# Gated delta-rule and gated-convolution hybrid layer for prompt and sample sequences

A Trainium2 kernel in Tile, and a series of changes to it. Each change is traced through the code, then its result is given.

The first phase walks groups of blocks, with the sample and the first 256-row prompt block in one group and each later prompt block alone, through eight `steps` of projections built from F16 high and low halves accumulated in PSUM. For each group `gates`, `decays`, `stage1`, `rnorms` and `subst` prepare the delta-rule chunks, and `finish` runs `merge`, `rec_a` and `rec_b` for the previous group during the next group's first four steps, and for the last group after the loop. The second phase closes pools `pe` and `pl`, reloads spilled tensors from DRAM, runs the gated convolution per 512-row block, and multiplies by `w_out` with a final normalization. TensorE does matmuls and transposes, ScalarE the table functions and copies, VectorE and GpSimd the elementwise work. Tile derives every semaphore from tile accesses and hands out the slots of each tag in the order of first writes.

## The inputs

The reference program's inputs, by name, type and shape:

~~~text
x_prompt: float32 [1, 4096, 1024]
x_sample: float32 [1, 32, 1024]
cache_conv_a: float32 [1, 1, 2, 512]
cache_conv_qkv: float32 [1, 1, 3, 1536]
state_gdn: float32 [1, 1, 4, 128, 128]
ln_pre: float32 [1, 1024]
w_in: float32 [1, 1024, 4104]
conv_a_w: float32 [1, 3, 512]
conv_qkv_w: float32 [1, 4, 1536]
a_log: float32 [1, 4]
dt_bias: float32 [1, 4]
gdn_norm_w: float32 [1, 128]
w_out: float32 [1, 1024, 1024]
ln_post: float32 [1, 1024]
~~~

## The kernel

This version passes the check below.

~~~python
import math
from contextlib import ExitStack
import concourse.bass as bass
import concourse.tile as tile
from concourse import mybir
from concourse._compat import with_exitstack
from concourse.masks import make_identity
F16 = mybir.dt.float16
BF16 = mybir.dt.bfloat16
F32 = mybir.dt.float32
I32 = mybir.dt.int32
AF = mybir.ActivationFunctionType
ALU = mybir.AluOpType
PSUM = bass.MemoryType.PSUM
DRAM = bass.MemoryType.DRAM
P = 128
D = 1024
KT = D // P
NH = 4
NB1 = 256
NB2 = 512
EPS = 1e-6
HS = 10
WS = 14
EXP_MASK = 0x7F800000
BIT = 1 << 23
def bc(ap, axis, n):
    shape = list(ap.shape)
    shape.insert(axis, n)
    return ap.unsqueeze(axis).to_broadcast(shape)
@with_exitstack
def hybrid_kernel(
    ctx: ExitStack,
    tc: tile.TileContext,
    x_prompt, x_sample, cache_conv_a, cache_conv_qkv, state_gdn, ln_pre, w_in,
    conv_a_w, conv_qkv_w, a_log, dt_bias, gdn_norm_w, w_out, ln_post,
    y_prompt, y_sample, nca_p, ncq_p, ngd_p, nca_s, ncq_s, ngd_s,
):
    nc = tc.nc
    V, G, A, T = nc.vector, nc.gpsimd, nc.scalar, nc.tensor
    SEQ = x_prompt.shape[1]
    NS = x_sample.shape[1]
    dma = nc.sync.dma_start
    x_p, x_s = x_prompt[0], x_sample[0]
    w_in, w_out = w_in[0], w_out[0]
    cp = ctx.enter_context(tc.tile_pool(name="cp", bufs=1))
    wp = ctx.enter_context(tc.tile_pool(name="wp", bufs=1))
    dp = ctx.enter_context(tc.tile_pool(name="dp", bufs=1, space=DRAM))
    def const(shape, dtype, name):
        return cp.tile(shape, dtype, tag=name, name=name)
    ident = const([P, P], F32, "ident")
    make_identity(nc, ident)
    tri = const([P, P], BF16, "tri")
    G.memset(tri, 1.0)
    G.affine_select(out=tri, in_=tri, pattern=[[1, P]], compare_op=ALU.is_ge, fill=0.0,
                    base=0, channel_multiplier=-1)
    rev = const([P, P], BF16, "rev")
    V.tensor_scalar(rev, tri, -1.0, 1.0, ALU.mult, ALU.add)
    hm = const([P, 1], F32, "hm")
    V.memset(hm[0:64], 1.0)
    V.memset(hm[64:128], 0.0)
    ctr = const([P, P + 1], BF16, "ctr")
    V.tensor_scalar(ctr[:, 0:P], tri, hm, None, ALU.subtract)
    V.tensor_scalar(ctr[:, P:P + 1], hm, -1.0, None, ALU.mult)
    ctr_s = const([NS, NS + 1], BF16, "ctrs")
    V.memset(ctr_s, 0.0)
    V.tensor_copy(ctr_s[:, 0:NS], tri[0:NS, 0:NS])
    ones16 = const([P, P], BF16, "ones16")
    V.memset(ones16, 1.0)
    one1 = const([1, 1], F32, "one1")
    V.memset(one1, 1.0)
    mneg = const([P, P], F32, "mneg")
    G.memset(mneg, 0.0)
    G.affine_select(out=mneg, in_=mneg, pattern=[[1, P]], compare_op=ALU.is_ge, fill=-1e4,
                    base=0, channel_multiplier=-1)
    lnp = const([P, KT], F32, "lnp")
    dma(lnp, ln_pre[0].rearrange("(k p) -> p k", p=P))
    nea = const([P, NH], F32, "nea")
    dma(nea, a_log[0:1, :].to_broadcast([P, NH]))
    A.activation(nea, nea, AF.Exp)
    V.tensor_scalar(nea, nea, -1.0, None, ALU.mult)
    dtb = const([P, NH], F32, "dtb")
    dma(dtb, dt_bias[0:1, :].to_broadcast([P, NH]))
    gwc = const([P, 1], F32, "gwc")
    dma(gwc, gdn_norm_w[0].rearrange("(p o) -> p o", o=1))
    usc = const([P, 32], F32, "usc")
    ug = const([P, 8], F32, "ug")
    cw = const([P, 4, 12], F32, "cw")
    ca = const([P, 3, 4], F32, "ca")
    def rsqrt(x, y, t):
        V.tensor_scalar(t.bitcast(I32), x.bitcast(I32), 1, None, ALU.logical_shift_right)
        V.tensor_scalar(y.bitcast(I32), t.bitcast(I32), -1, float(0x5F3759DF), ALU.mult, ALU.add)
        for _ in range(3):
            V.tensor_tensor(t, y, y, ALU.mult)
            V.scalar_tensor_tensor(t, t, -0.5, x, ALU.mult, ALU.mult)
            V.scalar_tensor_tensor(y, t, 1.5, y, ALU.add, ALU.mult)
    NB2P = SEQ // NB2
    hTd = [dp.tile([P, 2, KT, NB2], F16, tag=f"hTd{i}", name=f"hTd{i}") for i in range(NB2P)]
    hTd_s = dp.tile([P, 2, KT, NS], F16, tag="hTds", name="hTds")
    mgd = [dp.tile([P, NH, NB2], F32, tag=f"mgd{i}", name=f"mgd{i}") for i in range(NB2P)]
    mgd_s = dp.tile([P, NH, NS], F32, tag="mgds", name="mgds")
    wad = [dp.tile([P, 2, KT, P], F16, tag=f"wad{i}", name=f"wad{i}") for i in range(16)]
    blocks1 = [dict(s=1, n=NS, o=0, C=NS, first=True, last=True, id="s")]
    for i in range(SEQ // NB1):
        blocks1.append(dict(s=0, n=NB1, o=i * NB1, C=P, first=i == 0, last=i == SEQ // NB1 - 1, id=str(i)))
    blocks2 = [dict(s=1, n=NS, o=0, first=True, last=True, id="s")]
    for i in range(NB2P):
        blocks2.append(dict(s=0, n=NB2, o=i * NB2, first=i == 0, last=i == NB2P - 1, id=str(i)))
    def w_tile(slot, ct):
        hi = wp.tile([P, KT, P], F16, tag=f"wh{slot}", name=f"wh_{ct}")
        lo = wp.tile([P, KT, P], F16, tag=f"wl{slot}", name=f"wl_{ct}")
        return hi, lo
    W = {}
    wg = wp.tile([P, KT, 16], F16, tag="wg", name="wg")
    pp = ctx.enter_context(tc.tile_pool(name="pp", bufs=2, space=PSUM))
    def bank(tag, shape, nm):
        return pp.tile(shape, F32, tag=tag, bufs=1 if tag in "om" else 2, name=f"{tag}{nm}")
    early = ExitStack()
    late = ExitStack()
    pl = late.enter_context(tc.tile_pool(name="pl", bufs=1, side="right"))
    pe = early.enter_context(tc.tile_pool(name="pe", bufs=1, side="left"))
    def te(shape, dtype, tag, bufs=1, nm=""):
        return pe.tile(shape, dtype, tag=tag, bufs=bufs, name=f"{tag}{nm}")
    def tl(shape, dtype, tag, bufs=1, nm=""):
        return pl.tile(shape, dtype, tag=tag, bufs=bufs, name=f"{tag}{nm}")
    def prep(ct, hi, lo, c0, n, uout=None, urow_out=None):
        w = te([P, D], F32, "xt", 3, f"w{ct}").rearrange("p (k c) -> p k c", k=KT)[:, :, :n]
        dma(w, w_in[:, c0:c0 + n].rearrange("(k p) c -> p k c", p=P))
        V.tensor_tensor(w, w, bc(lnp, 2, n), ALU.mult)
        ab = te([P, D], BF16, "jb", 1, f"w{ct}").rearrange("p (k c) -> p k c", k=KT)[:, :, :n]
        A.activation(ab, w, AF.Abs)
        L = bank("g", [P, P], f"L{ct}")[:, :n]
        for k in range(KT):
            T.matmul(L, ones16, ab[:, k, :], start=k == 0, stop=k == KT - 1)
        e = te([P, P], I32, "we", 1, f"_{ct}")[:, :n]
        V.tensor_scalar(e.bitcast(F32), L, 2.0 ** -100, None, ALU.max)
        V.tensor_scalar(e, e, EXP_MASK, None, ALU.bitwise_and)
        s = te([P, P], I32, "wsc", 1, f"_{ct}")[:, :n]
        V.tensor_scalar(s, e, -1, float((254 + WS) * BIT), ALU.mult, ALU.add)
        V.tensor_tensor(w, w, bc(s.bitcast(F32), 1, KT), ALU.mult)
        A.activation(hi, w, AF.Copy)
        G.tensor_tensor(lo, w, hi, ALU.subtract)
        if urow_out is not None:
            V.tensor_scalar(urow_out.bitcast(I32), e, 1, float(-(WS + HS) * BIT), ALU.mult, ALU.add)
        else:
            u = te([1, P], I32, "wu", 1, f"_{ct}")
            V.tensor_scalar(u, e[0:1, :], 1, float(-(WS + HS) * BIT), ALU.mult, ALU.add)
            up = bank("g", [P, 1], f"u{ct}")
            T.matmul(up, u.bitcast(F32), one1, start=True, stop=True)
            V.tensor_copy(uout, up)
    order = {"exp": None, "silu": None}
    def queued(kind, fn):
        other = order["silu" if kind == "exp" else "exp"]
        if other is not None:
            with tc.issue_after(other):
                i = fn()
        else:
            i = fn()
        order[kind] = getattr(i, "ins", i)
    def xprep(b):
        n = b["n"]
        sfx = "s" if b["s"] else ""
        hi = te([P, KT, NS if b["s"] else NB1], F16, "hhi" + sfx, 1 if b["s"] else 2, b["id"])
        lo = te([P, KT, NS if b["s"] else NB1], F16, "hlo" + sfx, 1 if b["s"] else 2, b["id"])
        src = x_s if b["s"] else x_p
        for t0 in range(0, n, P):
            m = min(P, n - t0)
            nm = f"{b['id']}_{t0}"
            xt = te([P, D], F32, "xt", 3, nm)
            dma(xt[:m], src[b["o"] + t0:b["o"] + t0 + m, :])
            jb = te([P, D], BF16, "jb", 1, nm)
            ss = te([P, 3], F32, "xss", 2, nm)[:m]
            A.activation(jb[:m], xt[:m], AF.Square, accum_out=ss[:, 0:1])
            V.tensor_scalar(ss[:, 0:1], ss[:, 0:1], 2.0 ** (-2 * HS) / D, EPS * 2.0 ** (-2 * HS), ALU.mult, ALU.add)
            rsqrt(ss[:, 0:1], ss[:, 1:2], ss[:, 2:3])
            A.activation(xt[:m], xt[:m], AF.Copy, scale=ss[:, 1:2])
            for q in range(2):
                tp = bank("g", [P, 4, P], f"x{nm}_{q}")
                for k in range(4):
                    T.transpose(tp[:, k, :m], xt[:m, (4 * q + k) * P:(4 * q + k + 1) * P], ident[:m, :m])
                A.activation(hi[:, 4 * q:4 * q + 4, t0:t0 + m], tp[:, :, :m], AF.Copy)
                V.tensor_tensor(lo[:, 4 * q:4 * q + 4, t0:t0 + m], tp[:, :, :m],
                                hi[:, 4 * q:4 * q + 4, t0:t0 + m], ALU.subtract)
        if b["s"]:
            dma(hTd_s[:, 0], hi)
            dma(hTd_s[:, 1], lo)
        else:
            dst, o = hTd[b["o"] // NB2], b["o"] % NB2
            dma(dst[:, 0, :, o:o + n], hi)
            dma(dst[:, 1, :, o:o + n], lo)
        b["hi"], b["lo"] = hi, lo
    def gates(b):
        C = b["C"]
        nch = b["nch"] = b["n"] // C
        nr = nch * NH
        hi, lo = b["hi"], b["lo"]
        nm = b["id"]
        def small(shape, tag, dtype=F32, bufs=2):
            return (tl if tag in ("E3", "bl", "bls") else te)(shape, dtype, tag, bufs, nm)
        gp = bank("g", [P, 2, 16], f"gate{nm}")[:C, :nch]
        for c in range(nch):
            for k in range(KT):
                T.matmul(gp[:, c, :], hi[:, k, c * C:(c + 1) * C], wg[:, k, :], start=k == 0, stop=False)
            for k in range(KT):
                T.matmul(gp[:, c, 0:8], lo[:, k, c * C:(c + 1) * C], wg[:, k, 0:8], start=False, stop=k == KT - 1)
        g16 = small([P, 2, 16], "g16")[:C, :nch]
        V.tensor_copy(g16, gp)
        z = small([P, 2, 8], "gz")[:C, :nch]
        V.tensor_tensor(z, g16[:, :, 0:8], g16[:, :, 8:16], ALU.add)
        V.tensor_tensor(z, z, bc(ug[:C], 1, nch), ALU.mult)
        V.tensor_tensor(z[:, :, 0:4], z[:, :, 0:4], bc(dtb[:C], 1, nch), ALU.add)
        ex = small([P, 2, 8], "gex")[:C, :nch]
        V.scalar_tensor_tensor(ex[:, :, 0:4], z[:, :, 0:4], -1.0, z[:, :, 0:4], ALU.mult, ALU.min)
        V.tensor_scalar(ex[:, :, 4:8], z[:, :, 4:8], -1.0, None, ALU.mult)
        queued("exp", lambda: A.activation(ex, ex, AF.Exp))
        u = small([P, 2, 8], "gu")[:C, :nch]
        V.tensor_scalar(u, ex, 1.0, None, ALU.add)
        sp = small([P, 2, 4], "gsp")[:C, :nch]
        queued("exp", lambda: A.activation(sp, u[:, :, 0:4], AF.Ln))
        ru = small([P, 2, 8], "ru")[:C, :nch]
        V.reciprocal(ru, u)
        beta = small([P, 2, NH], "beta")[:C, :nch]
        V.tensor_copy(beta, ru[:, :, 4:8])
        V.scalar_tensor_tensor(u[:, :, 0:4], u[:, :, 0:4], 1.0, ex[:, :, 0:4], ALU.subtract, ALU.subtract)
        V.tensor_tensor(u[:, :, 0:4], u[:, :, 0:4], ru[:, :, 0:4], ALU.mult)
        V.tensor_tensor(sp, sp, u[:, :, 0:4], ALU.subtract)
        V.scalar_tensor_tensor(sp, z[:, :, 0:4], 0.0, sp, ALU.max, ALU.add)
        V.tensor_tensor(sp, sp, bc(nea[:C], 1, nch), ALU.mult)
        spf = sp.rearrange("p c h -> p (c h)")
        g3 = small([P, 3, 8], "g3", BF16)[:C, :, :nr]
        V.tensor_copy(g3[:, 0], spf)
        V.tensor_tensor(spf, spf, g3[:, 0], ALU.subtract)
        V.tensor_copy(g3[:, 1], spf)
        V.tensor_tensor(g3[:, 2], spf, g3[:, 1], ALU.subtract)
        cm = ctr if C == P else ctr_s
        cs = bank("g", [P, 512], f"cs{nm}")
        pc = cs[:C, 0:9 * nr].rearrange("p (t a e) -> p t a e", t=3, a=3)
        for t, m in enumerate((rev[:C, :C], tri[:C, :C], cm[:C, :C])):
            T.matmul(pc[:, t], m, g3, start=True, stop=True)
        prow = cs[:nr, 128:128 + C + 1]
        for a in range(3):
            T.matmul(prow, g3[:, a, :], cm[:C, :C + 1], start=a == 0, stop=a == 2)
        T.transpose(cs[:nr, 288:288 + C], beta.rearrange("p c h -> p (c h)"), ident[:C, :C])
        E3 = small([P, 4, 8], "E3", bufs=3)[:, :, :nr]
        V.tensor_reduce(E3[:C, 1:4], pc.rearrange("p t a e -> p t e a"), axis=mybir.AxisListType.X, op=ALU.add)
        row = small([8, P + 1], "row", bufs=1)[:nr, :C + 1]
        V.tensor_copy(row, prow)
        brow = small([8, P], "brow", bufs=1)[:nr, :C]
        V.tensor_copy(brow, cs[:nr, 288:288 + C])
        nb = C // 32
        gd = dp.tile([8, P + 1], F32, tag="gd", bufs=2, name=f"gd{nm}")[:nr, :C + 1]
        dma(gd, row)
        bd = dp.tile([8, P], F32, tag="bd", bufs=2, name=f"bd{nm}")[:nr, :C]
        dma(bd, brow)
        sfx = "s" if b["s"] else ""
        bl = small([P, 32], "bl" + sfx, bufs=1)
        if nr * nb < 32:
            V.memset(bl, 0.0)
        for g in range(4):
            dma(bl[32 * g:32 * g + nr * nb], bd.rearrange("r (b i) -> r b i", i=32))
        b["bl"] = bl
        b["gd"], b["E3"] = gd, E3
        E3v = E3.rearrange("p t (c h) -> p t c h", h=NH)
        b["egl"], b["ed"], b["e1"], b["beta"] = E3v[:, 0], E3v[:C, 1], E3v[:C, 2], beta
    def decays(b):
        C, nch, E3 = b["C"], b["nch"], b["E3"]
        nr = nch * NH
        sfx = "s" if b["s"] else ""
        gB = te([P, nr, C + 1], F32, "gB" + sfx, 1, b["id"])
        dma(gB, b["gd"].unsqueeze(0).to_broadcast([P, nr, C + 1]))
        V.tensor_tensor(E3[:, 0], gB[:, :, C - 1], gB[:, :, C], ALU.subtract)
        def exps():
            if C < P:
                A.activation(E3[:, 0], E3[:, 0], AF.Exp)
                return A.activation(E3[:C, 1:3], E3[:C, 1:3], AF.Exp)
            return A.activation(E3[:, 0:3], E3[:, 0:3], AF.Exp)
        queued("exp", exps)
        E = gB[:C, :, :C]
        for c in range(nch):
            for i in range(c * NH, (c + 1) * NH):
                V.scalar_tensor_tensor(E[:, i], E[:, i], E3[:C, 3, i:i + 1], mneg[:C, :C], ALU.subtract, ALU.min)
            queued("exp", lambda: A.activation(E[:, c * NH:(c + 1) * NH], E[:, c * NH:(c + 1) * NH], AF.Exp))
        b["E"] = E
    def proj(b, cts, nm):
        n = b["n"]
        pt = bank("pj", [P, 2, NB1], f"{b['id']}_{nm}")
        for i, ct in enumerate(cts):
            wh, wl = W[ct]
            for k in range(KT):
                T.matmul(pt[:, i, :n], wh[:, k, :], b["hi"][:, k, :n], start=k == 0, stop=False)
                T.matmul(pt[:, i, :n], wh[:, k, :], b["lo"][:, k, :n], start=False, stop=False)
                T.matmul(pt[:, i, :n], wl[:, k, :], b["hi"][:, k, :n], start=False, stop=k == KT - 1)
        return pt
    def qkv_pair(b, c0, dst):
        n = b["n"]
        pt = proj(b, (16 + c0, 17 + c0), f"c{c0}")
        u = te([P, 2, 3 + NB1], F32, "u", 2, f"{b['id']}_{c0}")
        V.tensor_copy(u[:, :, 0:3], b["hist"][:, c0:c0 + 2, :])
        A.activation(u[:, :, 3:3 + n], pt[:, :, :n], AF.Copy)
        V.tensor_copy(b["hist_new"][:, c0:c0 + 2, :], u[:, :, n:n + 3])
        for i in range(2):
            d = dst[:, i]
            V.tensor_scalar(d, u[:, i, 0:n], cw[:, 0, c0 + i:c0 + i + 1], None, ALU.mult)
            for j in range(1, 4):
                V.scalar_tensor_tensor(d, u[:, i, j:j + n], cw[:, j, c0 + i:c0 + i + 1], d, ALU.mult, ALU.add)
        queued("silu", lambda: A.activation(dst, dst, AF.Silu))
    def z_pair(b, c0):
        n = b["n"]
        pt = proj(b, (28 + c0, 29 + c0), f"z{c0}")
        for i in range(2):
            queued("silu", lambda: A.activation(b["zg"][:, c0 + i, :n], pt[:, i, :n], AF.Silu,
                                                scale=usc[:, 28 + c0 + i:29 + c0 + i]))
    def stage1(b, c):
        C = b["C"]
        qk = b["qk"]
        sl = slice(c * C, (c + 1) * C)
        ss = b["ss"]
        nm = f"{b['id']}_{c}"
        jk = te([P, P], BF16, "jk", 2, nm)
        for x in range(2):
            tp = bank("g", [P, NH, P], f"t{x}{nm}")
            for h in range(NH):
                T.transpose(tp[:C, h, :], qk[:, h, x, sl], ident)
            for h in range(NH):
                A.activation(jk[:C], tp[:C, h, :], AF.Square, accum_out=ss[:, c, x, h:h + 1])
            if x == 0:
                kd = tl([P, NH, P], F32, "kd", 4, nm)[:C]
                V.tensor_tensor(kd, tp[:C], bc(b["ed"][:, c], 2, P), ALU.mult)
                b["kd"].append(kd)
        M = tl([P, NH, P], F32, "M", 4, nm)[:C, :, :C]
        at = tl([P, NH, P], F32, "at", 4, nm)[:C, :, :C]
        E = b["E"][:, c * NH:(c + 1) * NH]
        for g in range(2):
            gq = bank("g", [P, 2, 2, P], f"q{g}{nm}")[:C, :, :, :C]
            for h in range(2):
                T.matmul(gq[:, h], qk[:, 2 * g + h, 0, sl], qk[:, 2 * g + h, :, sl], start=True, stop=True)
            V.tensor_tensor(M[:, 2 * g:2 * g + 2], gq[:, :, 0], E[:, 2 * g:2 * g + 2], ALU.mult)
            V.tensor_tensor(at[:, 2 * g:2 * g + 2], gq[:, :, 1], E[:, 2 * g:2 * g + 2], ALU.mult)
        b["M"].append(M)
        b["at"].append(at)
        for q in range(C // 32):
            s = slice(32 * q, 32 * q + 32)
            dma(b["lad"][c, :, q].rearrange("h j i -> j h i"), M[s, :, s])
    def rnorms(b):
        C, nch = b["C"], b["nch"]
        r = te([P, 2, 2, NH], F32, "r", 2, b["id"])[:C, :nch]
        rf = r.rearrange("p c x h -> p (c x h)")
        rt = te([P, 2, 2, NH], F32, "rt", 2, b["id"])[:C, :nch].rearrange("p c x h -> p (c x h)")
        sf = b["ss"].rearrange("p c x h -> p (c x h)")
        V.tensor_scalar(sf, sf, EPS, None, ALU.add)
        rsqrt(sf, rf, rt)
        sm = tl([P, 5, 2, NH], F32, "sm", 3, b["id"])[:C, :, :nch]
        rk, rq = r[:, :, 0], r[:, :, 1]
        br, nb_, nbe, cc, c2 = (sm[:, i] for i in range(5))
        V.tensor_tensor(br, b["beta"], rk, ALU.mult)
        V.scalar_tensor_tensor(nb_, br, -1.0, rk, ALU.mult, ALU.mult)
        V.tensor_tensor(nbe, nb_, b["e1"], ALU.mult)
        V.tensor_scalar(cc, rq, P ** -0.5, None, ALU.mult)
        V.scalar_tensor_tensor(c2, cc, 1.0 / P, cc, ALU.mult, ALU.mult)
        b.update(br=br, nb_=nb_, nbe=nbe, cc=cc, c2=c2)
    def subst(b):
        nb = b["C"] // 32
        nl = b["nch"] * NH * nb
        la = tl([P, 32, 32], F32, "la", 1, b["id"])
        lt = tl([P, 32, 8], F32, "lt", 1, b["id"])
        if nl < 32:
            G.memset(la, 0.0)
        for g in range(4):
            dma(la[32 * g:32 * g + nl], b["lad"].rearrange("c h q j i -> (c h q) j i"))
        rl = tl([P, 32], F32, "rl", 1, b["id"])
        V.tensor_scalar(rl, la.rearrange("p a b -> p (a b)")[:, ::33], EPS, None, ALU.add)
        V.reciprocal(rl, rl)
        V.tensor_tensor(rl, rl, b["bl"], ALU.mult)
        G.memset(lt, 0.0)
        for g in range(4):
            G.memset(lt.rearrange("p a b -> p (a b)")[32 * g:32 * g + 32, 64 * g:64 * g + 64:9], 1.0)
        G.tensor_tensor(la, la, bc(rl, 1, 32), ALU.mult)
        for j in range(31):
            r, w = 31 - j, min(j + 1, 8)
            tm = tl([P, 192], F32, "ltm", 1, f"{b['id']}_{j}")[:, :r * w].rearrange("p (r w) -> p r w", w=w)
            G.tensor_tensor(tm, bc(la[:, j, j + 1:32], 2, w), bc(lt[:, j, 0:w], 1, r), ALU.mult)
            G.tensor_tensor(lt[:, j + 1:32, 0:w], lt[:, j + 1:32, 0:w], tm, ALU.subtract)
        ltd = dp.tile([4, 32, 256], F32, tag="ltd", bufs=2, name=f"ltd{b['id']}")
        dma(ltd.rearrange("g l f -> (g l) f"), lt.rearrange("p a b -> p (a b)"))
        b["Tc"] = []
        for c in range(b["nch"]):
            tcl = tl([P, NH, 32], F32, "Tcs" if b["s"] else "Tc", 1 if b["s"] else 2, f"{b['id']}_{c}")[:b["C"]]
            src = ltd[:, c * NH * nb:(c + 1) * NH * nb].rearrange("g (h q) f -> g h (q f)", q=nb)
            src = src.rearrange("g h (p e) -> p h g e", e=8)
            for h in range(NH):
                dma(tcl[:, h].rearrange("p (g e) -> p g e", e=8), src[:, h])
            b["Tc"].append(tcl)
    NU = 2
    Us = [tl([P, NH, P], F32, f"U{i}") for i in range(NU)]
    for u in Us:
        G.memset(u, 0.0)
    ucount = [0]
    def merge(b, c):
        C = b["C"]
        nb = C // 32
        Tc, M, nb_ = b["Tc"][c], b["M"][c], b["nb_"]
        U = Us[ucount[0] % NU]
        ucount[0] += 1
        b["U"].append(U)
        for q in range(nb):
            s = slice(32 * q, 32 * q + 32)
            V.transpose(U[s, :, s], Tc[s])
        if nb == 1:
            return
        nm = f"{b['id']}_{c}"
        X = tl([P, NH, 32], F32, "X", 1, nm)
        pm = bank("m", [P, 512], nm)
        px = pm[:, 0:128].rearrange("p (h e) -> p h e", h=NH)
        pu = pm[:, 128:256].rearrange("p (h e) -> p h e", h=NH)
        pt = pm[0:64, 256:512].rearrange("p (h e) -> p h e", h=NH)
        py = pm[:, 0:256].rearrange("p (h e) -> p h e", h=NH)
        pv = pt
        for q in (0, 2):
            s0, s1 = slice(32 * q, 32 * q + 32), slice(32 * q + 32, 32 * q + 64)
            for h in range(NH):
                T.matmul(px[s1, h], M[s0, h, s1], Tc[s0, h], start=True, stop=True)
            V.tensor_tensor(X[s1], px[s1], bc(nb_[s1, c], 2, 32), ALU.mult)
        for q in (0, 2):
            s0, s1 = slice(32 * q, 32 * q + 32), slice(32 * q + 32, 32 * q + 64)
            for h in range(NH):
                T.matmul(pu[s0, h], X[s1, h], U[s1, h, s1], start=True, stop=True)
            A.activation(U[s0, :, s1], pu[s0], AF.Copy)
        for h in range(NH):
            T.transpose(pt[:, h], U[0:64, h, 0:64], ident[:64, :64])
        Y = tl([P, NH, 64], F32, "Y", 1, nm)
        T1 = Y[0:64]
        A.activation(T1, pt, AF.Copy)
        for h in range(NH):
            T.matmul(py[64:128, h], M[0:64, h, 64:128], T1[:, h], start=True, stop=True)
        V.tensor_tensor(Y[64:128], py[64:128], bc(nb_[64:128, c], 2, 64), ALU.mult)
        for h in range(NH):
            T.matmul(pv[:, h], Y[64:128, h], U[64:128, h, 64:128], start=True, stop=True)
        A.activation(U[0:64, :, 64:128], pv, AF.Copy)
    state = {}
    def rec_a(b, c):
        C = b["C"]
        nm = f"{b['id']}_{c}"
        sl = slice(c * C, (c + 1) * C)
        qk, v, U, kd = b["qk"], b["v"], b["U"][c], b["kd"][c]
        S = state[b["s"]]
        vt = bank("r", [P, NH, P], f"t{nm}")[:C]
        for h in range(NH):
            T.transpose(vt[:, h], v[:, h, sl], ident)
        R = tl([P, NH, P], F32, "R", 2, nm)[:C]
        for h in range(NH):
            A.activation(R[:, h], vt[:, h], AF.Copy, scale=b["br"][:, c, h:h + 1])
        pk = bank("r", [P, NH, P], f"k{nm}")[:C]
        for h in range(NH):
            T.matmul(pk[:, h], qk[:, h, 0, sl], S[:, h], start=True, stop=True)
        for h in range(NH):
            V.scalar_tensor_tensor(R[:, h], pk[:, h], b["nbe"][:, c, h:h + 1], R[:, h], ALU.mult, ALU.add)
        pq = bank("r", [P, NH, P], f"q{nm}")[:C]
        for h in range(NH):
            T.matmul(pq[:, h], qk[:, h, 1, sl], S[:, h], start=True, stop=True)
        o = tl([P, NH, P], F32, "o", 2, nm)[:C]
        for h in range(NH):
            A.activation(o[:, h], pq[:, h], AF.Copy, scale=b["e1"][:, c, h:h + 1])
        pv = bank("r", [P, NH, P], f"v{nm}")[:C]
        for h in range(NH):
            T.matmul(pv[:, h], U[:C, h, :C], R[:, h], start=True, stop=True)
        vn = tl([P, NH, P], F32, "vn", 1, nm)[:C]
        A.activation(vn, pv, AF.Copy)
        pS = bank("r", [P, NH, P], f"S{nm}")
        for h in range(NH):
            T.matmul(pS[:, h], kd[:, h], vn[:, h], start=True, stop=True)
        Sn = tl([P, NH, P], F32, "S", 3, nm)
        for h in range(NH):
            V.scalar_tensor_tensor(Sn[:, h], S[:, h], b["egl"][:, c, h:h + 1], pS[:, h], ALU.mult, ALU.add)
        state[b["s"]] = Sn
        b["rec"] = (o, vn)
    def rec_b(b, c):
        C = b["C"]
        nm = f"{b['id']}_{c}"
        sl = slice(c * C, (c + 1) * C)
        o, vn = b["rec"]
        po = bank("o", [P, NH, P], f"o{nm}")[:C]
        for h in range(NH):
            T.matmul(po[:, h], b["at"][c][:, h], vn[:, h], start=True, stop=True)
        V.tensor_tensor(o, o, po, ALU.add)
        so = tl([P, 3, NH], F32, "so", 2, nm)[:C]
        jk = tl([P, P], BF16, "jo", 2, nm)
        for h in range(NH):
            A.activation(jk[:C], o[:, h], AF.Square, accum_out=so[:, 0, h:h + 1])
        f = so[:, 1]
        V.tensor_tensor(so[:, 0], so[:, 0], b["c2"][:, c], ALU.mult)
        V.tensor_scalar(so[:, 0], so[:, 0], EPS, None, ALU.add)
        rsqrt(so[:, 0], f, so[:, 2])
        V.tensor_tensor(f, f, b["cc"][:, c], ALU.mult)
        V.tensor_tensor(o, o, bc(f, 2, P), ALU.mult)
        pm = bank("o", [P, NH, P], f"m{nm}")[:, :, :C]
        for h in range(NH):
            T.transpose(pm[:, h], o[:, h], ident[:C, :C])
        mg = b["zg"][:, :, sl]
        V.scalar_tensor_tensor(mg, pm, gwc, mg, ALU.mult, ALU.mult)
        if b["s"]:
            dma(mgd_s, mg)
        else:
            o0 = b["o"] + c * C
            dma(mgd[o0 // NB2][:, :, o0 % NB2:o0 % NB2 + C], mg)
    def setup_block(b):
        b["nch"] = b["n"] // b["C"]
        b["qk"] = tl([P, NH, 2, NB1], F32, "qk", 3, b["id"])
        b["v"] = tl([P, NH, NB1], F32, "v", 2, b["id"])
        b["zg"] = tl([P, NH, NB1], F32, "zg", 2, b["id"])
        b["hist_new"] = te([P, 12, 3], F32, "hist", 4, b["id"])
        b["ss"] = te([P, 2, 2, NH], F32, "ss", 2, b["id"])[:b["C"], :b["nch"]]
        nb = b["C"] // 32
        b["lad"] = dp.tile([2, NH, 4, 32, 32], F32, tag=f"lad{nb}", bufs=2, name=f"lad{b['id']}")[:b["nch"], :, :nb]
        b["kd"], b["M"], b["at"], b["U"] = [], [], [], []
    def prep_b(ct):
        W[ct] = w_tile(ct - 16, ct)
        prep(ct, W[ct][0], W[ct][1], ct * P, P, uout=usc[:, ct:ct + 1])
        if ct < 28:
            c = ct - 16
            V.tensor_tensor(cw[:, :, c], cw[:, :, c], usc[:, ct:ct + 1].to_broadcast([P, 4]), ALU.mult)
    wa_next = [0]
    def prep_a():
        ct = wa_next[0]
        if ct >= 16:
            return
        wa_next[0] += 1
        hl = te([P, D], F32, "xt", 3, f"wa{ct}").bitcast(F16).rearrange("p (x k c) -> p x k c", x=2, k=KT)
        prep(ct, hl[:, 0], hl[:, 1], ct * P, P, uout=usc[:, ct:ct + 1])
        dma(wad[ct], hl)
    def init_hist(b, ct):
        c = ct - 16
        inv = te([P, 1], I32, "inv", 2, f"{ct}")
        V.tensor_scalar(inv, usc[:, ct:ct + 1].bitcast(I32), -1, float(254 * BIT), ALU.mult, ALU.add)
        V.tensor_scalar(b["hist"][:, c], hq[:, :, c], inv.bitcast(F32), None, ALU.mult)
    def out_hist(b):
        ho = te([P, 3, 12], F32, "ho", 1, b["id"])
        V.tensor_tensor(ho.rearrange("p j c -> p c j"), b["hist_new"], bc(usc[:, 16:28], 2, 3), ALU.mult)
        hp = bank("g", [36, P], f"ho{b['id']}")
        T.transpose(hp, ho.rearrange("p j c -> p (j c)"), ident)
        hr = te([36, P], F32, "cst", 1, "hr" + b["id"])
        V.tensor_copy(hr, hp)
        dma((ncq_s if b["s"] else ncq_p)[0, 0].rearrange("j (c p) -> (j c) p", p=P), hr)
    def out_state(b):
        dma((ngd_s if b["s"] else ngd_p)[0, 0].rearrange("h k v -> k h v"), state[b["s"]])
    groups = [blocks1[0:2]] + [[b] for b in blocks1[2:]]
    smp = blocks1[0]
    xprep(smp)
    prep("g", wg[:, :, 0:8], wg[:, :, 8:16], 4096, 8, urow_out=ug)
    xprep(blocks1[1])
    cst = te([48, P], F32, "cst")
    dma(cst, conv_qkv_w[0].rearrange("j (c p) -> (j c) p", p=P))
    cps = bank("g", [P, 48], "cst")
    T.transpose(cps, cst, ident[:48, :48])
    V.tensor_copy(cw.rearrange("p j c -> p (j c)"), cps)
    cst2 = te([36, P], F32, "cst")
    dma(cst2, cache_conv_qkv[0, 0].rearrange("j (c p) -> (j c) p", p=P))
    cps2 = bank("g", [P, 36], "cst2")
    T.transpose(cps2, cst2, ident[:36, :36])
    hq = te([P, 3, 12], F32, "hq")
    V.tensor_copy(hq.rearrange("p j c -> p (j c)"), cps2)
    S0 = tl([P, NH, P], F32, "S", 3, "s0")
    dma(S0, state_gdn[0, 0].rearrange("h k v -> k h v"))
    state[1] = S0
    Z0 = tl([P, NH, P], F32, "S", 3, "z0")
    V.memset(Z0, 0.0)
    state[0] = Z0
    for b in groups[0]:
        gates(b)
        decays(b)
        b["hist"] = te([P, 12, 3], F32, "hist", 4, f"i{b['id']}")
    V.memset(blocks1[1]["hist"], 0.0)
    steps = [("k", 4), ("k", 6), ("q", 0), ("q", 2), ("v", 8), ("v", 10), ("z", 0), ("z", 2)]
    def finish(prevs, si):
        for p in prevs:
            n = p["nch"]
            if si == 0:
                merge(p, 0)
            elif si == 1:
                if n > 1:
                    merge(p, 1)
                rec_a(p, 0)
            elif si == 2:
                rec_b(p, 0)
                if n > 1:
                    rec_a(p, 1)
            elif si == 3:
                if n > 1:
                    rec_b(p, 1)
                if p["last"]:
                    out_state(p)
    prevs = []
    for gi, grp in enumerate(groups):
        for b in grp:
            setup_block(b)
            if gi:
                b["hist"] = groups[gi - 1][-1]["hist_new"]
        for si, (kind, c0) in enumerate(steps):
            if gi == 0:
                for c in (c0, c0 + 1):
                    ct = (28 if kind == "z" else 16) + c
                    prep_b(ct)
                    if kind != "z":
                        init_hist(smp, ct)
            for b in grp:
                n = b["n"]
                if kind == "z":
                    z_pair(b, c0)
                elif kind == "v":
                    qkv_pair(b, c0, b["v"][:, c0 - 8:c0 - 6, :n])
                else:
                    h0 = c0 % 4
                    qkv_pair(b, c0, b["qk"][:, h0:h0 + 2, 0 if kind == "k" else 1, :n])
            finish(prevs, si)
            if si == 2 and gi + 1 < len(groups):
                xprep(groups[gi + 1][0])
            if si in (4, 5):
                for b in grp:
                    if si - 4 < b["nch"]:
                        stage1(b, si - 4)
            if si == 5:
                for b in grp:
                    rnorms(b)
                    subst(b)
            if si == 3 and gi + 1 < len(groups):
                gates(groups[gi + 1][0])
            if si == 6 and gi >= 1 or si == 2 and gi == 4:
                prep_a()
        if gi + 1 < len(groups):
            decays(groups[gi + 1][0])
        for b in grp:
            if b["last"]:
                out_hist(b)
        prevs = grp
    while wa_next[0] < 16:
        prep_a()
    early.close()
    for si in range(4):
        finish(prevs, si)
    late.close()
    pe2 = ctx.enter_context(tc.tile_pool(name="pe2", bufs=1, side="left", reuse_waits="tile"))
    pl2 = ctx.enter_context(tc.tile_pool(name="pl2", bufs=1, side="right", reuse_waits="tile"))
    def t2(shape, dtype, tag, bufs=1, nm=""):
        return pe2.tile(shape, dtype, tag=tag, bufs=bufs, name=f"{tag}{nm}")
    def t3(shape, dtype, tag, bufs=1, nm=""):
        return pl2.tile(shape, dtype, tag=tag, bufs=bufs, name=f"{tag}{nm}")
    for a in range(4):
        for g in (2, 1, 0, 3):
            ct = 4 * g + a
            W[ct] = w_tile(ct, ct)
            dma(W[ct][0], wad[ct][:, 0])
            dma(W[ct][1], wad[ct][:, 1])
    csa = t2([12, P], F32, "csta")
    dma(csa, conv_a_w[0].rearrange("j (c p) -> (j c) p", p=P))
    cpa = bank("g", [P, 12], "cpa")
    T.transpose(cpa, csa, ident[:12, :12])
    uu = t2([P, 4], F32, "uu")
    V.tensor_tensor(uu, usc[:, 4:8], usc[:, 8:12], ALU.mult)
    inv = t2([P, 4], I32, "inva")
    V.tensor_scalar(inv, uu.bitcast(I32), -1, float(254 * BIT), ALU.mult, ALU.add)
    V.tensor_tensor(ca, cpa.rearrange("p (j c) -> p j c", c=4), bc(uu, 1, 3), ALU.mult)
    csa2 = t2([8, P], F32, "csta", 1, "2")
    dma(csa2, cache_conv_a[0, 0].rearrange("j (c p) -> (j c) p", p=P))
    cpa2 = bank("g", [P, 8], "cpa2")
    T.transpose(cpa2, csa2, ident[:8, :8])
    hsa = t2([P, 4, 2], F32, "hista", 4, "s")
    V.tensor_tensor(hsa.rearrange("p c j -> p j c"), cpa2.rearrange("p (j c) -> p j c", c=4),
                    bc(inv.bitcast(F32), 1, 2), ALU.mult)
    hza = t2([P, 4, 2], F32, "hista", 4, "z")
    V.memset(hza, 0.0)
    lnq = t3([P, D], F32, "lnq")
    woh = t3([P, KT, D], F16, "woh")
    wol = t3([P, KT, D], F16, "wol")
    rm = t3([P, KT], F32, "rm")
    def prep_out(m):
        w = t3([P, D], F32, "xr", 2, f"w{m}")
        dma(w, w_out[m * P:(m + 1) * P, :])
        jk = t3([P, D], F32, "y", 1, f"w{m}")
        L = t3([P, 1], F32, "woL", 2, f"{m}")
        A.activation(jk, w, AF.Abs, accum_out=L)
        e = t3([P, 2], I32, "woe", 2, f"{m}")
        V.tensor_scalar(L, L, 2.0 ** -100, None, ALU.max)
        V.tensor_scalar(e[:, 0:1], L.bitcast(I32), EXP_MASK, None, ALU.bitwise_and)
        V.tensor_scalar(e[:, 1:2], e[:, 0:1], -1, float((254 + WS) * BIT), ALU.mult, ALU.add)
        V.tensor_scalar(rm[:, m:m + 1].bitcast(I32), e[:, 0:1], 1, float(-WS * BIT), ALU.mult, ALU.add)
        V.tensor_scalar(w, w, e[:, 1:2].bitcast(F32), None, ALU.mult)
        A.activation(woh[:, m], w, AF.Copy)
        V.tensor_tensor(wol[:, m], w, woh[:, m], ALU.subtract)
    def a_start(b, i):
        n = b["n"]
        if b["s"]:
            hTs = t2([P, 2, KT, NB2], F16, "hT", 2, "s").rearrange("p x k n -> p (x k n)")
            b["hT"] = hTs[:, 0:2 * KT * NS].rearrange("p (x k n) -> p x k n", x=2, k=KT)
            dma(b["hT"], hTd_s)
            b["hist"] = hsa
        else:
            b["hT"] = t2([P, 2, KT, NB2], F16, "hT", 2, b["id"])
            dma(b["hT"], hTd[b["o"] // NB2])
            b["hist"] = hza if b["first"] else blocks2[i - 1]["hist_new"]
        b["hist_new"] = t2([P, 4, 2], F32, "hista", 4, b["id"])
        sfx = "s" if b["s"] else ""
        b["ma"] = []
        b["mg"] = None
    def a_tile(b, a):
        n = b["n"]
        hT = b["hT"]
        pts = []
        for g, tag in ((2, "pj"), (1, "pj"), (0, "g"), (3, "g")):
            pt = bank(tag, [P, NB2], f"a{b['id']}_{a}_{g}")[:, :n]
            wh, wl = W[4 * g + a]
            for k in range(KT):
                T.matmul(pt, wh[:, k], hT[:, 0, k, :n], start=k == 0, stop=False)
                T.matmul(pt, wh[:, k], hT[:, 1, k, :n], start=False, stop=False)
                T.matmul(pt, wl[:, k], hT[:, 0, k, :n], start=False, stop=k == KT - 1)
            pts.append(pt)
        pX, pC, pB, pZ = pts
        nm = f"{b['id']}_{a}"
        xs = t2([P, NB2], F32, "xs", 1, nm)[:, :n]
        A.activation(xs, pX, AF.Copy)
        cx = t2([P, 2 + NB2], F32, "cx", 1, nm)
        V.tensor_copy(cx[:, 0:2], b["hist"][:, a])
        V.tensor_tensor(cx[:, 2:2 + n], pC, xs, ALU.mult)
        V.tensor_copy(b["hist_new"][:, a], cx[:, n:n + 2])
        cv = xs
        V.tensor_scalar(cv, cx[:, 0:n], ca[:, 0, a:a + 1], None, ALU.mult)
        for j in (1, 2):
            V.scalar_tensor_tensor(cv, cx[:, j:j + n], ca[:, j, a:a + 1], cv, ALU.mult, ALU.add)
        V.scalar_tensor_tensor(cv, pB, usc[:, a:a + 1], cv, ALU.mult, ALU.mult)
        if b["s"]:
            y = t2([P, NS], F32, "mas", 4, nm)
        else:
            y = t2([P, NB2], F32, "ma", 5, nm)
        A.activation(y, pZ, AF.Silu, scale=usc[:, 12 + a:13 + a])
        V.tensor_tensor(y, cv, y, ALU.mult)
        b["ma"].append(y)
    def mix_pair(b):
        n = b["n"]
        if b["s"]:
            mg = t3([P, NH, NS], F32, "mgs", 1, "s")
            dma(mg, mgd_s)
        else:
            mg = t3([P, NH, NB2], F32, "mg", 1, b["id"])
            dma(mg, mgd[b["o"] // NB2])
        mix = b["ma"] + [mg[:, h] for h in range(NH)]
        ap_ = bank("r", [P, NB2], f"am{b['id']}")[:, :n]
        for i, m in enumerate((4, 5, 6, 7, 0, 1, 2, 3)):
            ab = t3([P, NB2], BF16, "mab", 2, f"{b['id']}_{m}")[:, :n]
            A.activation(ab, mix[m], AF.Abs, scale=rm[:, m:m + 1])
            T.matmul(ap_, ones16, ab, start=i == 0, stop=i == KT - 1)
        e = t3([P, NB2], I32, "me", 1, b["id"])[:, :n]
        V.tensor_scalar(e.bitcast(F32), ap_, 2.0 ** -100, None, ALU.max)
        V.tensor_scalar(e, e, EXP_MASK, None, ALU.bitwise_and)
        s = t3([P, NB2], I32, "msc", 1, b["id"])[:, :n]
        V.tensor_scalar(s, e, -1, float((254 + WS) * BIT), ALU.mult, ALU.add)
        V.tensor_scalar(e[0:1], e[0:1], 1, float(-WS * BIT), ALU.mult, ALU.add)
        nt = (n + P - 1) // P
        ip = bank("r", [P, 4], f"ip{b['id']}")
        for t in range(nt):
            m = min(P, n - t * P)
            T.matmul(ip[:m, t:t + 1], e[0:1].bitcast(F32)[:, t * P:t * P + m], one1, start=True, stop=True)
        iv = t3([P, 4], F32, "iv", 2, b["id"])
        V.tensor_copy(iv[:min(P, n), :nt], ip[:min(P, n), :nt])
        if b["s"]:
            mh, ml = (t3([P, KT, NS], F16, x, 1, "s") for x in ("mhs", "mls"))
        else:
            mh, ml = (t3([P, KT, NB2], F16, x, 1, b["id"]) for x in ("mh", "ml"))
        for m in range(KT):
            V.scalar_tensor_tensor(mix[m], mix[m], rm[:, m:m + 1], s.bitcast(F32), ALU.mult, ALU.mult)
            A.activation(mh[:, m], mix[m], AF.Copy)
            V.tensor_tensor(ml[:, m], mix[m], mh[:, m], ALU.subtract)
        b["pair"] = (mh, ml, iv)
    def out_tile(b, t):
        mh, ml, iv = b["pair"]
        src, dst = (x_s, y_sample[0]) if b["s"] else (x_p, y_prompt[0])
        m = min(P, b["n"] - t * P)
        r0 = b["o"] + t * P
        ts = slice(t * P, t * P + m)
        nm = f"{b['id']}_{t}"
        xt = t3([P, D], F32, "xr", 2, nm)[:m]
        dma(xt, src[r0:r0 + m, :])
        ss = t3([P, 4], F32, "oss", 2, nm)[:m]
        y = t3([P, D], F32, "y", 1, nm)[:m]
        ops = []
        for hf, tag in enumerate(("r", "om"[t % 2])):
            op = bank(tag, [P, 512], f"w{nm}")[:m]
            cs = slice(hf * 512, hf * 512 + 512)
            for k in range(KT):
                T.matmul(op, mh[:, k, ts], woh[:, k, cs], start=k == 0, stop=False)
                T.matmul(op, mh[:, k, ts], wol[:, k, cs], start=False, stop=False)
                T.matmul(op, ml[:, k, ts], woh[:, k, cs], start=False, stop=k == KT - 1)
            A.activation(y[:, cs], op, AF.Square, scale=iv[:m, t:t + 1], accum_out=ss[:, hf:hf + 1])
            ops.append(op)
        V.tensor_tensor(ss[:, 0:1], ss[:, 0:1], ss[:, 1:2], ALU.add)
        V.tensor_scalar(ss[:, 0:1], ss[:, 0:1], 1.0 / D, EPS, ALU.mult, ALU.add)
        rsqrt(ss[:, 0:1], ss[:, 1:2], ss[:, 2:3])
        V.tensor_tensor(ss[:, 1:2], ss[:, 1:2], iv[:m, t:t + 1], ALU.mult)
        for hf, op in enumerate(ops):
            cs = slice(hf * 512, hf * 512 + 512)
            V.scalar_tensor_tensor(y[:, cs], op, ss[:, 1:2], lnq[:m, cs], ALU.mult, ALU.mult)
        G.tensor_tensor(xt, y, xt, ALU.add)
        dma(dst[r0:r0 + m, :], xt)
    def out_conv_a(b):
        ho = t2([P, 2, 4], F32, "hoa", 1, b["id"])
        V.tensor_tensor(ho.rearrange("p j c -> p c j"), b["hist_new"], bc(uu, 2, 2), ALU.mult)
        hp = bank("g", [8, P], f"hoa{b['id']}")
        T.transpose(hp, ho.rearrange("p j c -> p (j c)"), ident)
        hr = t2([8, P], F32, "csta", 1, "hr" + b["id"])
        V.tensor_copy(hr, hp)
        dma((nca_s if b["s"] else nca_p)[0, 0].rearrange("j (c p) -> (j c) p", p=P), hr)
    def out_block(b):
        for t in range((b["n"] + P - 1) // P):
            out_tile(b, t)
    sb, pb = blocks2[0], blocks2[1:]
    a_start(sb, 0)
    for a in range(4):
        a_tile(sb, a)
    out_conv_a(sb)
    dma(lnq, ln_post[0:1, :].to_broadcast([P, D]))
    a_start(pb[0], 1)
    for a in range(4):
        a_tile(pb[0], a)
    for m in range(KT):
        prep_out(m)
    mix_pair(sb)
    out_block(sb)
    for i, b in enumerate(pb):
        mix_pair(b)
        if i + 1 < len(pb):
            a_start(pb[i + 1], i + 2)
            a_tile(pb[i + 1], 0)
        out_block(b)
        if i + 1 < len(pb):
            for a in range(1, 4):
                a_tile(pb[i + 1], a)
        else:
            out_conv_a(b)
_INS = ["x_prompt", "x_sample", "cache_conv_a", "cache_conv_qkv", "state_gdn", "ln_pre", "w_in",
        "conv_a_w", "conv_qkv_w", "a_log", "dt_bias", "gdn_norm_w", "w_out", "ln_post"]
def _outs(seq, dec):
    return [
        ((1, seq, D), "float32"), ((1, dec, D), "float32"),
        ((1, 1, 2, 512), "float32"), ((1, 1, 3, 1536), "float32"), ((1, 1, NH, P, P), "float32"),
        ((1, 1, 2, 512), "float32"), ((1, 1, 3, 1536), "float32"), ((1, 1, NH, P, P), "float32"),
    ]
def kernel(**inputs):
    import numpy as _np
    import concourse.bacc as _bacc
    from concourse.bass_utils import run_bass_kernel_spmd as _run
    nc = _bacc.Bacc("TRN2", target_bir_lowering=False, num_devices=1)
    arrays, args = {}, []
    for name in _INS:
        a = _np.ascontiguousarray(inputs[name])
        arrays[f"in_{name}_dram"] = a
        args.append(nc.dram_tensor(f"in_{name}_dram", a.shape, mybir.dt.from_np(a.dtype), kind="ExternalInput").ap())
    outs = _outs(inputs["x_prompt"].shape[1], inputs["x_sample"].shape[1])
    for i, (shape, dtype) in enumerate(outs):
        args.append(nc.dram_tensor(f"out_{i}_dram", shape, mybir.dt.from_np(_np.dtype(dtype)), kind="ExternalOutput").ap())
    with tile.TileContext(nc, schedule_with_timeline_sim=True) as tc:
        hybrid_kernel(tc, *args)
    r = _run(nc, [arrays], core_ids=[0])
    return tuple(r.results[0][f"out_{i}_dram"] for i in range(len(outs)))
~~~

## The check

Each version is built for the chip and then run in the instruction-level simulator with its race detector on. The run must end, and the outputs must be finite and agree with the reference within bounds. A version can fail by a data race (a PSUM bank conflict among them), a semaphore race, a deadlock, NaN or inf, wrong values, a read of memory that it has not written, or a refusal by the build. The simulator fills memory that was never written with NaN and refuses most reads of bytes that still belong to an earlier tile. Tile gives a tile its slot at its first write; tiles of one tag take their slots in the order in which the code first writes them, while other ready work may be reordered; a deadlock over slots is found when the kernel is built.

## Change 1, to the kernel above

~~~diff
--- before.py
+++ after.py
@@ -328,14 +328,14 @@
                 V.tensor_tensor(kd, tp[:C], bc(b["ed"][:, c], 2, P), ALU.mult)
                 b["kd"].append(kd)
         M = tl([P, NH, P], F32, "M", 4, nm)[:C, :, :C]
-        at = tl([P, NH, P], F32, "at", 4, nm)[:C, :, :C]
+        at = tl([P, NH, P], F32, "at", 4, nm)[:C]
         E = b["E"][:, c * NH:(c + 1) * NH]
         for g in range(2):
             gq = bank("g", [P, 2, 2, P], f"q{g}{nm}")[:C, :, :, :C]
             for h in range(2):
                 T.matmul(gq[:, h], qk[:, 2 * g + h, 0, sl], qk[:, 2 * g + h, :, sl], start=True, stop=True)
             V.tensor_tensor(M[:, 2 * g:2 * g + 2], gq[:, :, 0], E[:, 2 * g:2 * g + 2], ALU.mult)
-            V.tensor_tensor(at[:, 2 * g:2 * g + 2], gq[:, :, 1], E[:, 2 * g:2 * g + 2], ALU.mult)
+            V.tensor_tensor(at[:, 2 * g:2 * g + 2, :C], gq[:, :, 1], E[:, 2 * g:2 * g + 2], ALU.mult)
         b["M"].append(M)
         b["at"].append(at)
         for q in range(C // 32):
@@ -384,7 +384,8 @@
         dma(ltd.rearrange("g l f -> (g l) f"), lt.rearrange("p a b -> p (a b)"))
         b["Tc"] = []
         for c in range(b["nch"]):
-            tcl = tl([P, NH, 32], F32, "Tcs" if b["s"] else "Tc", 1 if b["s"] else 2, f"{b['id']}_{c}")[:b["C"]]
+            tcl = te([P, NH, 32], F32, "Tcs", 1, "s") if b["s"] else tl([P, NH, 32], F32, "Tc", 2, f"{b['id']}_{c}")
+            tcl = tcl[:b["C"]]
             src = ltd[:, c * NH * nb:(c + 1) * NH * nb].rearrange("g (h q) f -> g h (q f)", q=nb)
             src = src.rearrange("g h (p e) -> p h g e", e=8)
             for h in range(NH):
@@ -480,12 +481,12 @@
         o, vn = b["rec"]
         po = bank("o", [P, NH, P], f"o{nm}")[:C]
         for h in range(NH):
-            T.matmul(po[:, h], b["at"][c][:, h], vn[:, h], start=True, stop=True)
+            T.matmul(po[:, h], b["at"][c][:, h, :C], vn[:, h], start=True, stop=True)
         V.tensor_tensor(o, o, po, ALU.add)
         so = tl([P, 3, NH], F32, "so", 2, nm)[:C]
-        jk = tl([P, P], BF16, "jo", 2, nm)
-        for h in range(NH):
-            A.activation(jk[:C], o[:, h], AF.Square, accum_out=so[:, 0, h:h + 1])
+        jk = b["at"][c]
+        for h in range(NH):
+            A.activation(jk[:, h], o[:, h], AF.Square, accum_out=so[:, 0, h:h + 1])
         f = so[:, 1]
         V.tensor_tensor(so[:, 0], so[:, 0], b["c2"][:, c], ALU.mult)
         V.tensor_scalar(so[:, 0], so[:, 0], EPS, None, ALU.add)
@@ -732,6 +733,9 @@
         A.activation(y, pZ, AF.Silu, scale=usc[:, 12 + a:13 + a])
         V.tensor_tensor(y, cv, y, ALU.mult)
         b["ma"].append(y)
+    for b in blocks2[1:-1]:
+        b["mm"] = lambda shape, nm: t3(shape, F16, "mm", 1, nm)
+    blocks2[-1]["mm"] = lambda shape, nm: t2(shape, F16, "hT", 2, "m" + nm)
     def mix_pair(b):
         n = b["n"]
         if b["s"]:
~~~

The change stores `at` at full width and reuses it as the `Square` scratch in `rec_b`, moves the sample's `Tcs` tile from pool `pl` to `pe`, and adds uncalled `mm` lambdas. Two things are to be checked: whether each `Square` write into `b["at"][c]` follows the `po` matmuls that read it, and whether the last read of `Tcs` in `merge` precedes `early.close()`.

In `rec_b` the four matmuls into `po` read `b["at"][c][:, h, :C]`. `V.tensor_tensor(o, o, po, ALU.add)` then reads all four heads of `po` and writes `o`, and each `Square` reads `o`. So every write to `jk[:, h]` follows the add, which follows all four reads of `at`. The tile is `[P, NH, P]`, so 128 columns fit, and the sample's unwritten columns past `C` are never read. `at` now lives until the `Square` calls. Group 0 takes three of its four slots; group 1 writes two more at `si` 4 and 5, after `rec_b` at `si` 2 and 3 has freed the earlier ones.

The sample has one chunk, so tag `Tcs` holds one tile, filled in `subst` and read only in `merge(p, 0)`. That call runs at `si == 0` of group 1. `pb[0]` requires `SEQ` of at least 512, hence two 256-row blocks and a group 1 inside the loop. `early.close()` stands after that loop, so the last read precedes it. The `mm` lambdas allocate nothing, since nothing calls them.

Verdict: it passes the check.

Result: the version passed the check.

## Change 2, to the kernel above

~~~diff
--- before.py
+++ after.py
@@ -595,10 +595,15 @@
             if gi:
                 b["hist"] = groups[gi - 1][-1]["hist_new"]
         for si, (kind, c0) in enumerate(steps):
+            if gi == 0 and si == 4:
+                for b in grp:
+                    gates(b)
+                    decays(b)
             if gi == 0:
                 for c in (c0, c0 + 1):
                     ct = (28 if kind == "z" else 16) + c
-                    prep_b(ct)
+                    if ct not in W:
+                        prep_b(ct)
                     if kind != "z":
                         init_hist(smp, ct)
             for b in grp:
~~~

The change calls `gates` and `decays` again for the first group at `si == 4`, keeping the earlier calls, and skips `prep_b` for tiles already in `W`. Two things are to be checked: whether the one `bl` slot can serve the next block's `gates` at `si == 3` and the repeated `gates` before `subst`, and whether three `E3` slots suffice for the added tiles.

`bl = small([P, 32], "bl" + sfx, bufs=1)` gives prompt blocks one slot; the sample uses `bls`. First writes come in code order: block 0 before the loop, block 1 at `si == 3`, block 0 again at `si == 4`. The repeat rebinds `b["bl"]`, so block 0's first tile has no reader and frees the slot after its DMAs. Block 1's tile takes it until `V.tensor_tensor(rl, rl, b["bl"], ALU.mult)` in block 1's `subst`, at `gi == 1`, `si == 5`.

That `rl` comes from block 1's `la`, whose tag also has one slot, held by block 0. Block 0's `la` must still pass `G.tensor_tensor(la, la, bc(rl, 1, 32), ALU.mult)`, whose `rl` needs block 0's second `bl`. That tile waits for block 1's. The circle is closed, with no slot free in either tag.

Tag `E3` fills three slots with sample, block 0 and block 1. The first two are last read in the early `decays`, because the repeat rebinds their views, so the two added tiles reuse those slots. `E3` suffices; the build deadlocks on `bl`.

Verdict: it deadlocks.

Result: the version deadlocked.

~~~text
DeadlockException: Deadlock detected!
Tile bl0_1557 (needed by I-1558, InstDMACopy from kernel.py::260) is waiting for a slot of tag 'bl' of pool 'pl' (bufs=1); all of that tag's slots are held by bl1_1394.
Tile lt1_3634 (needed by I-3643, InstMemset from kernel.py::374) is waiting for a slot of tag 'lt' of pool 'pl' (bufs=1); all of that tag's slots are held by lt0_2222.
Tile la1_3633 (needed by I-3635, InstDMACopy from kernel.py::369) is waiting for a slot of tag 'la' of pool 'pl' (bufs=1); all of that tag's slots are held by la0_2221.
Tile wh_0_19906 (needed by I-19908, InstDMACopy from kernel.py::655) is waiting for a slot of tag 'wh0' of pool 'wp' (bufs=1); all of that tag's slots are held by wh_16_867.
[cut]
~~~

## Change 3, on top of change 1

This one passes the check and is taken as given; later changes start from it.

~~~diff
--- before.py
+++ after.py
@@ -733,9 +733,6 @@
         A.activation(y, pZ, AF.Silu, scale=usc[:, 12 + a:13 + a])
         V.tensor_tensor(y, cv, y, ALU.mult)
         b["ma"].append(y)
-    for b in blocks2[1:-1]:
-        b["mm"] = lambda shape, nm: t3(shape, F16, "mm", 1, nm)
-    blocks2[-1]["mm"] = lambda shape, nm: t2(shape, F16, "hT", 2, "m" + nm)
     def mix_pair(b):
         n = b["n"]
         if b["s"]:
~~~

## Change 4, on top of change 3

~~~diff
--- before.py
+++ after.py
@@ -596,6 +596,10 @@
             if gi:
                 b["hist"] = groups[gi - 1][-1]["hist_new"]
         for si, (kind, c0) in enumerate(steps):
+            if gi == 0 and si == 4:
+                for b in grp:
+                    gates(b)
+                    decays(b)
             if gi == 0:
                 for c in (c0, c0 + 1):
                     ct = (28 if kind == "z" else 16) + c
~~~

The change adds a second `gates` and `decays` call for each block of the first group at `si == 4`, leaving the calls before the loop in place. Two things are to be checked: whether `hi`, `lo` and `wg` still hold the first group's data at the second call, and whether the `bl` slot claimed by `gates` at `si == 3` can pass to the repeated call.

Prompt tiles `hi` and `lo` have two slots per tag. Blocks 0 and 1 take them, block 1 through `xprep` at `si == 2`; block 2 asks only at `gi == 1`. The sample's tags hold one tile each, and `wg` is written once, by `prep("g", ...)`. The second call therefore reads the first group's own data, and this place holds.

Tag `bl` has `bufs=1`. Its first writes are block 0 before the loop, block 1 in `gates(groups[gi + 1][0])` at `si == 3`, then block 0 again at `si == 4`. The early block 0 tile loses its reader when `b["bl"] = bl` is executed again, so it leaves after its four DMAs and block 1's tile moves in. Only block 1's `subst` reads that tile, one group later.

That `subst` must first load `la`, also `bufs=1` and held by block 0. Block 0 keeps `la` through its 31 elimination steps, which need `la` scaled by `rl`, and `rl` is multiplied by block 0's second `bl`. That `bl` waits on block 1, block 1 waits on `la`, and `la` waits on that `bl`: a deadlock at build.

Verdict: it deadlocks.

Result: the version deadlocked.

~~~text
DeadlockException: Deadlock detected!
Tile bl0_1557 (needed by I-1558, InstDMACopy from kernel.py::260) is waiting for a slot of tag 'bl' of pool 'pl' (bufs=1); all of that tag's slots are held by bl1_1394.
Tile lt1_3631 (needed by I-3640, InstMemset from kernel.py::374) is waiting for a slot of tag 'lt' of pool 'pl' (bufs=1); all of that tag's slots are held by lt0_2222.
Tile la1_3630 (needed by I-3632, InstDMACopy from kernel.py::369) is waiting for a slot of tag 'la' of pool 'pl' (bufs=1); all of that tag's slots are held by la0_2221.
Tile wh_0_19873 (needed by I-19875, InstDMACopy from kernel.py::655) is waiting for a slot of tag 'wh0' of pool 'wp' (bufs=1); all of that tag's slots are held by wh_16_867.
[cut]
~~~

## Change 5, on top of change 3

~~~diff
--- before.py
+++ after.py
@@ -126,10 +126,11 @@
     def prep(ct, hi, lo, c0, n, uout=None, urow_out=None):
         w = te([P, D], F32, "xt", 3, f"w{ct}").rearrange("p (k c) -> p k c", k=KT)[:, :, :n]
         dma(w, w_in[:, c0:c0 + n].rearrange("(k p) c -> p k c", p=P))
-        V.tensor_tensor(w, w, bc(lnp, 2, n), ALU.mult)
+        first = ct == "g" or ct >= 16
+        (G if first else V).tensor_tensor(w, w, bc(lnp, 2, n), ALU.mult)
         ab = te([P, D], BF16, "jb", 1, f"w{ct}").rearrange("p (k c) -> p k c", k=KT)[:, :, :n]
         A.activation(ab, w, AF.Abs)
-        L = bank("g", [P, P], f"L{ct}")[:, :n]
+        L = bank("r" if first else "m", [P, P], f"L{ct}")[:, :n]
         for k in range(KT):
             T.matmul(L, ones16, ab[:, k, :], start=k == 0, stop=k == KT - 1)
         e = te([P, P], I32, "we", 1, f"_{ct}")[:, :n]
@@ -139,13 +140,13 @@
         V.tensor_scalar(s, e, -1, float((254 + WS) * BIT), ALU.mult, ALU.add)
         V.tensor_tensor(w, w, bc(s.bitcast(F32), 1, KT), ALU.mult)
         A.activation(hi, w, AF.Copy)
-        G.tensor_tensor(lo, w, hi, ALU.subtract)
+        (V if first and ct != "g" and ct % 2 else G).tensor_tensor(lo, w, hi, ALU.subtract)
         if urow_out is not None:
             V.tensor_scalar(urow_out.bitcast(I32), e, 1, float(-(WS + HS) * BIT), ALU.mult, ALU.add)
         else:
             u = te([1, P], I32, "wu", 1, f"_{ct}")
             V.tensor_scalar(u, e[0:1, :], 1, float(-(WS + HS) * BIT), ALU.mult, ALU.add)
-            up = bank("g", [P, 1], f"u{ct}")
+            up = bank("o" if first else "m", [P, 1], f"u{ct}")
             T.matmul(up, u.bitcast(F32), one1, start=True, stop=True)
             V.tensor_copy(uout, up)
     order = {"exp": None, "silu": None}
@@ -546,13 +547,14 @@
     groups = [blocks1[0:2]] + [[b] for b in blocks1[2:]]
     smp = blocks1[0]
     xprep(smp)
-    prep("g", wg[:, :, 0:8], wg[:, :, 8:16], 4096, 8, urow_out=ug)
-    xprep(blocks1[1])
     cst = te([48, P], F32, "cst")
     dma(cst, conv_qkv_w[0].rearrange("j (c p) -> (j c) p", p=P))
     cps = bank("g", [P, 48], "cst")
     T.transpose(cps, cst, ident[:48, :48])
     V.tensor_copy(cw.rearrange("p j c -> p (j c)"), cps)
+    prep_b(20)
+    xprep(blocks1[1])
+    prep_b(21)
     cst2 = te([36, P], F32, "cst")
     dma(cst2, cache_conv_qkv[0, 0].rearrange("j (c p) -> (j c) p", p=P))
     cps2 = bank("g", [P, 36], "cst2")
@@ -565,9 +567,8 @@
     Z0 = tl([P, NH, P], F32, "S", 3, "z0")
     V.memset(Z0, 0.0)
     state[0] = Z0
+    prep("g", wg[:, :, 0:8], wg[:, :, 8:16], 4096, 8, urow_out=ug)
     for b in groups[0]:
-        gates(b)
-        decays(b)
         b["hist"] = te([P, 12, 3], F32, "hist", 4, f"i{b['id']}")
     V.memset(blocks1[1]["hist"], 0.0)
     steps = [("k", 4), ("k", 6), ("q", 0), ("q", 2), ("v", 8), ("v", 10), ("z", 0), ("z", 2)]
@@ -596,10 +597,15 @@
             if gi:
                 b["hist"] = groups[gi - 1][-1]["hist_new"]
         for si, (kind, c0) in enumerate(steps):
+            if gi == 0 and si == 4:
+                for b in grp:
+                    gates(b)
+                    decays(b)
             if gi == 0:
                 for c in (c0, c0 + 1):
                     ct = (28 if kind == "z" else 16) + c
-                    prep_b(ct)
+                    if ct not in W:
+                        prep_b(ct)
                     if kind != "z":
                         init_hist(smp, ct)
             for b in grp:
~~~

The change moves some `prep` work between engines and PSUM tags, runs `prep_b(20)` and `prep_b(21)` early, and moves the first group's `gates` and `decays` to `si == 4`. Two things are to be checked: whether the single `bl` slot can serve block 1's `gates` before block 0's, and whether each `cw` column is scaled exactly once, after `cps` is copied in.

Tag `bl` has one slot, and the sample is kept apart under `bls`. With the calls before the loop gone, its first writer is `gates(groups[gi + 1][0])` at `si == 3` of group 0, which is block 1. Block 0's `gates` stands at `si == 4`, so its tile is second. Block 1's tile is released by its only reader, `V.tensor_tensor(rl, rl, b["bl"], ALU.mult)` in `subst` at `gi == 1`, `si == 5`.

Before that line block 1 needs `la`, a tag with one slot, which block 0's `subst` claims before block 1's, at `gi == 0`, `si == 5`. Block 0 releases `la` only after scaling it by `rl` and running 31 elimination steps, and its `rl` needs block 0's `bl`. Block 0's `bl` waits for block 1's, block 1's for `la`, and `la` for block 0's `bl`.

For `cw`, the copy from `cps` precedes `prep_b(20)` and `prep_b(21)`, which scale columns 4 and 5. `if ct not in W` skips those two in the loop, and the other ten columns occur once each. That place holds; the build stops in the `bl` circle.

Verdict: it deadlocks.

Result: the version deadlocked.

~~~text
DeadlockException: Deadlock detected!
Tile bl0_1380 (needed by I-1381, InstDMACopy from kernel.py::261) is waiting for a slot of tag 'bl' of pool 'pl' (bufs=1); all of that tag's slots are held by bl1_1217.
Tile lt1_3454 (needed by I-3463, InstMemset from kernel.py::375) is waiting for a slot of tag 'lt' of pool 'pl' (bufs=1); all of that tag's slots are held by lt0_2045.
Tile la1_3453 (needed by I-3455, InstDMACopy from kernel.py::370) is waiting for a slot of tag 'la' of pool 'pl' (bufs=1); all of that tag's slots are held by la0_2044.
Tile u3_4_4906 (needed by I-4907, InstTensorCopy from kernel.py::299) is waiting for a slot of tag 'u' of pool 'pe' (bufs=2); all of that tag's slots are held by u2_10_4515, u2_8_4416.
[cut]
~~~
